# A change to a kernel

A Trainium2 kernel in Tile. Each change is traced through the code before it is run; then its result is given, and at the end why.

## The inputs

From the reference program:

~~~python
D_MODEL = 2048
BATCH = 1
SEQ = 256
DEPTH = 1
PLE_DIM = 256
MIX_WIDTH = D_MODEL
N_HEADS = 8
QK_NOPE_DIM = 128
QK_ROPE_DIM = 64
V_HEAD_DIM = 128
QK_HEAD_DIM = QK_NOPE_DIM + QK_ROPE_DIM
Q_LORA = 512
KV_LORA = 256
ATTN_WIDTH = N_HEADS * V_HEAD_DIM
ROPE_THETA = 10000.0
Q_BLOCK = 128
SSM_WIDTH = MIX_WIDTH - ATTN_WIDTH
SSM_GROUP = 16
SSM_GROUPS = SSM_WIDTH // SSM_GROUP
SSM_STATE = 64
DT_MIN = 1e-3
DT_MAX = 1e-1
N_IN = Q_LORA + KV_LORA + QK_ROPE_DIM + SSM_WIDTH
D_FF = int(math.ceil((8 * D_MODEL / 3) / 256) * 256)
EPS = 1e-6
kernel_name = "hybrid_mla_s5_parallel_heads"
_first_inputs = setup_inputs
_narrow_inputs = setup_inputs
~~~

The reference program's inputs, by name, type and shape:

~~~text
x: float32 [1, 256, 2048]
p: float32 [1, 1, 256, 256]
positions: int32 [1, 256]
g_mix_norm: float32 [1, 2048]
w_in: float32 [1, 2048, 1856]
g_q_lora: float32 [1, 512]
w_uq: float32 [1, 512, 1536]
g_kv_lora: float32 [1, 256]
w_ukv: float32 [1, 256, 2048]
g_q_head: float32 [1, 192]
g_k_head: float32 [1, 192]
lam_re: float32 [1, 64, 64]
lam_im: float32 [1, 64, 64]
log_dt: float32 [1, 64]
b_re: float32 [1, 64, 64, 16]
b_im: float32 [1, 64, 64, 16]
c_re: float32 [1, 64, 16, 64]
c_im: float32 [1, 64, 16, 64]
d_skip: float32 [1, 64, 16]
w_glu: float32 [1, 1024, 1024]
b_glu: float32 [1, 1024]
g_out_attn: float32 [1, 1024]
g_out_ssm: float32 [1, 1024]
w_o: float32 [1, 2048, 2048]
g_ffn_norm: float32 [1, 2048]
w_gate: float32 [1, 2048, 5632]
w_up: float32 [1, 2048, 5632]
w_down: float32 [1, 5632, 2048]
g_ple_norm: float32 [1, 2048]
w_ple_gate: float32 [1, 2048, 2048]
w_ple_proj: float32 [1, 256, 2048]
~~~

## The kernel

This version passes the check below. Parts that the changes do not touch are left out, as marked.

~~~python
import math
from collections import deque
from contextlib import ExitStack
import numpy as np
import concourse.bass as bass
import concourse.tile as tile
from concourse import mybir
from concourse._compat import with_exitstack
F32 = mybir.dt.float32
F32R = mybir.dt.float32r
I32 = mybir.dt.int32
AF = mybir.ActivationFunctionType
ALU = mybir.AluOpType
AX = mybir.AxisListType
D = 2048
TOK = 256
# ... lines 17 to 21 left out
MAGIC = 12582912.0
# ... lines 23 to 28 left out
SIN_SCALE = 6.283185
# ... lines 30 to 33 left out
class Slots:
# ... lines 35 to 45 left out
    def get(self, shape, name, dtype=F32):
        n = 0
        while True:
            t = self.try_get(shape, name, dtype)
            if t is not None:
                return t
            n += 1
            if n > 2000:
                raise RuntimeError(f"no slot for {name}: {self.held()}")
            yield None
    def get_n(self, n, shape, name, dtype=F32):
        k = 0
        while len(self.free) < n:
            k += 1
            if k > 2000:
                raise RuntimeError(f"no {n} slots for {name}: {self.held()}")
            yield None
        return [self.try_get(shape, name, dtype) for _ in range(n)]
    def put(self, *ts):
        for t in ts:
            tag, _ = self.own.pop(id(t))
            self.free.append(tag)
class Sched:
    SLACK = 2.5
    def __init__(self):
        self.tasks, self.flags = [], set()
        self.pe = self.dve = self.act = 0.0
    def add(self, gen, prio=1):
        if prio == 0:
            for v in gen:
                if v is None:
                    break
            else:
                return
        self.tasks.append([prio, gen])
        self.tasks.sort(key=lambda x: x[0])
# ... lines 82 to 95 left out
    def until(self, flag):
        n = 0
        while flag not in self.flags:
            self.step()
            self.pe += 1.0
            n += 1
            if n > 2000:
                raise RuntimeError(f"{flag} never comes")
class Weights:
    RAW, PART = 3, 4
    def __init__(self, nc, pool, sched):
        self.nc, self.pool, self.sched, self.chunks = nc, pool, sched, []
        self.raw, self.part, self.n_dma, self.n_split = {}, {}, 0, 0
        self.extra, self.native = {}, set()
    def block(self, w, k0, nk, c0, n):
        ids = []
        for k in range(k0, k0 + nk, 2):
            ids.append(len(self.chunks))
            self.chunks.append((w, k, c0, n))
        return ids
# ... lines 116 to 148 left out
        self.sched.pe = max(self.sched.pe, t)
# ... lines 150 to 157 left out
):
    nc = tc.nc
    V, A, T = nc.vector, nc.scalar, nc.tensor
    big = ctx.enter_context(tc.tile_pool(name="big", bufs=1))
    wts = ctx.enter_context(tc.tile_pool(name="wts", bufs=1))
    con = ctx.enter_context(tc.tile_pool(name="con", bufs=1))
    sml = ctx.enter_context(tc.tile_pool(name="sml", bufs=2))
    psa = ctx.enter_context(tc.tile_pool(name="psa", bufs=1, space=bass.MemoryType.PSUM))
    psb = ctx.enter_context(tc.tile_pool(name="psb", bufs=1, space=bass.MemoryType.PSUM))
    dram = ctx.enter_context(tc.tile_pool(name="scratch", bufs=1, space=bass.MemoryType.DRAM))
    S = Slots(big, [f"s{i}" for i in range(39)])
    PP = Slots(psb, [f"pp{i}" for i in range(4)])
# ... lines 170 to 187 stand in the diff
    blk["down"] = [W.block(w_down, 0, 44, 512 * b, 512) for b in range(4)]
    blk["ple"] = [W.block(w_ple_gate, 0, 16, 512 * b, 512) for b in range(4)]
    def wait_get(shape, name, dtype=F32):
        n = 0
        while True:
            t = S.try_get(shape, name, dtype)
            if t is not None:
                return t
            sched.step()
            sched.pe += 1.0
            n += 1
            if n > 2000:
                raise RuntimeError(f"no slot for {name}: {S.held()}")
    def wait_n(n, shape, name, dtype=F32):
        return [wait_get(shape, name, dtype) for _ in range(n)]
# ... lines 203 to 207 left out
    half_pi = con.tile([128, 1], F32, name="half_pi")
# ... lines 209 to 213 left out
    rx, rx2, fq, fq2, fk, fk2 = (stat(n, 2) for n in ("rx", "rx2", "fq", "fq2", "fk", "fk2"))
    r_a, r_s, r_f, r_p = (stat(n, 2) for n in ("r_a", "r_s", "r_f", "r_p"))
# ... lines 216 to 229 left out
        return any(a.tensor.name.startswith(("acc", "pp_")) for a in aps)
    def tt(o, a, b, op=ALU.mult):
        V.tensor_tensor(out=o, in0=a, in1=b, op=op)
        sched.dve += size(o) * 1.05e-3 + 0.1
    def ts(o, a, s1, s2=None, op0=ALU.mult, op1=ALU.add):
        V.tensor_scalar(out=o, in0=a, scalar1=s1, scalar2=s2, op0=op0, **({} if s2 is None else {"op1": op1}))
        sched.dve += size(o) * 0.55e-3 + 0.1
    def stt(o, a, s, b, op0=ALU.mult, op1=ALU.add):
        V.scalar_tensor_tensor(out=o, in0=a, scalar=s, in1=b, op0=op0, op1=op1)
        sched.dve += size(o) * 1.05e-3 + 0.1
    def act(o, i, f, **k):
        A.activation(out=o, in_=i, func=f, **k)
        sched.act += size(o) * 0.83e-3 + 0.19 + 0.09 * sum(n in k for n in ("accum_out",))
    def mm(o, a, b, start, stop):
        T.matmul(out=o, lhsT=a, rhs=b, start=start, stop=stop)
    def small(n):
        sched.pe += n
# ... lines 247 to 249 left out
        V.tensor_scalar(out=h, in0=v.bitcast(I32), scalar1=1, scalar2=None, op0=ALU.logical_shift_right)
        V.tensor_scalar(out=o.bitcast(I32), in0=h, scalar1=-1.0, scalar2=float(0x5F3759DF), op0=ALU.mult, op1=ALU.add)
        sched.dve += 0.6
        for _ in range(3):
# ... lines 254 to 256 left out
    def split(hi, lo, src, g=None):
# ... lines 258 to 263 left out
    def transpose(o, i, idt=None):
        T.transpose(out=o, in_=i, identity=ident if idt is None else idt)
        small(0.11)
# ... lines 267 to 278 left out
        return [psa.tile([128, 512], F32, tag="acc", bufs=4, name="acc") for _ in range(2)]
    def block(ids, lhs, need=None):
        accs = accs2()
        for i, cid in enumerate(ids):
            if need is not None:
                need(W.chunks[cid][1])
            chunk(cid, accs, lhs, i == 0, i == len(ids) - 1)
        return accs
    def pp_get(name):
        return PP.get([128, 512], "pp_" + name)
    def quarter(pt, i):
        return pt[:, i * 128:i * 128 + 128]
    def splits(*items):
        for hi, lo, src, g in items:
            if g is None:
                act(hi, src, AF.Copy)
            else:
                act(hi, src, AF.Copy, scale=g)
        yield None
        for hi, lo, src, g in items:
            if g is None:
                tt(lo, src, hi.bitcast(F32), ALU.subtract)
            else:
                stt(lo, src, g, hi.bitcast(F32), ALU.mult, ALU.subtract)
    st = {}
    def s5_params():
# ... lines 305 to 311 stand in the diff
        sub = [w[:, i] for w in ws for i in range(4)]
        lr, dt, xx, th, mg1, mgm, k1, r1, s1, c1, rm, sm, cm, prr, pri, tmp = sub
        zer = c1[:, :].rearrange("p (a b) -> p a b", b=64)[:, :, 0:48]
        nc.gpsimd.memset(zer, 0.0)
        nc.gpsimd.dma_start(out=kflat[:, 0:4, 0:48], in_=zer)
        nc.gpsimd.dma_start(out=kflat[:, 4:8, 0:48], in_=zer)
        NB = 160
        li = pr[:, 256:512]
        act(dt, pr[:, 512:768], AF.Exp)
        ts(lr, pr[:, 0:256], -1e-4, None, ALU.min)
# ... lines 322 to 349 left out
        act(cm, cm, AF.Sin, scale=-1.0, bias=half_pi)
# ... lines 351 to 359 left out
        V.reciprocal(out=den, in_=den)
        sched.dve += 1.0
        yield None
        ts(ar1, ar1, -1.0, None, ALU.add)
# ... lines 364 to 369 left out
        yield None
        tt(cre, cre, den)
        tt(cim, cim, t2, ALU.subtract)
        tt(prr, mgm, cm)
# ... lines 374 to 379 stand in the diff
        tt(t3, cim[:, :128], pri[:, :128])
        tt(tab[:, 1], cre[:, :128], pri[:, :128])
# ... lines 382 to 389 stand in the diff
        f4, f8 = lr[:, :32], lr[:, 32:64]
        kk = mg1
        ts(f4, rm[:, 224:256], INV_2PI)
        ts(f8, f4, 8.0, MAGIC, ALU.mult, ALU.add)
        ts(f8, f8, -MAGIC, None, ALU.add)
        stt(f8, f4, 8.0, f8, ALU.mult, ALU.subtract)
        V.tensor_copy(mg4[:, 0:32], mgm[:, 224:256])
        for f, t in ((f8, ta), (f4, tb)):
            t_ = t.rearrange("p (g a) -> p g a", a=8)
            tt(t_, f[:, :, None].to_broadcast([128, 32, 8]), a8c[:, None, :].to_broadcast([128, 32, 8]))
            ts(kk, t, MAGIC, -MAGIC, ALU.add, ALU.add)
            tt(t, t, kk, ALU.subtract)
# ... lines 402 to 436 stand in the diff
        br2, bi2 = (st["b2"][:, i].rearrange("p (g h) -> p g h", h=16) for i in range(2))
        cb = [c[:, 128:160, None].to_broadcast([128, 32, 16]) for c in (cre, cim)]
        e0, e1 = (et[:, 512 * i:512 * i + 512].rearrange("p (g h) -> p g h", h=16) for i in range(2))
        tt(e0, br2, cb[0])
        tt(e1, bi2, cb[1])
        yield 1
        for s in range(2):
            p = slice(64 * s, 64 * s + 64)
            tt(bb[0][p, :, 16 * s:16 * s + 16], e0[p], e1[p], ALU.subtract)
        yield 1
        tt(e0, bi2, cb[0])
        tt(e1, br2, cb[1])
        yield 1
        for s in range(2):
# ... lines 451 to 556 stand in the diff
                v = yield from S.get([128, 8, 2, 4, 16], "uv")
                i_ = acc[t].rearrange("p (r q i h) -> p q r i h", r=2, q=2, h=16)[:, ih]
                for j in range(4):
                    act(v[:, :, :, 3 - j, :].rearrange("p i r h -> p r i h"), i_, AF.Copy, scale=rxm[:, t, j:j + 1])
                yield None
                for i in range(8):
                    mm(pt[:, i * 64 + 32 * t:i * 64 + 32 * t + 32], v[:, i].rearrange("p r j h -> p (r j h)"),
                       st["sel"], True, True)
# ... lines 565 to 678 stand in the diff
        V.tensor_copy(pf, rt["pos"])
        for t in range(2):
            ts(ang[:, t], rt["invf"], pf[:, t:t + 1])
        ts(kq, ang, INV_2PI, MAGIC, ALU.mult, ALU.add)
        ts(kq, kq, -MAGIC, None, ALU.add)
        for c in (P1, P2, P3, P4):
            stt(ang, kq, -c, ang)
        ts(ang, ang, PI_F, -PI_F, ALU.min, ALU.max)
        yield None
        act(sn, ang, AF.Sin)
        act(co, ang, AF.Abs)
        act(co, co, AF.Sin, scale=-1.0, bias=half_pi)
        yield None
        for i, (g, tab) in enumerate(((0, co), (1, sn), (1, co), (0, sn), (2, co), (3, sn), (3, co), (2, sn))):
# ... lines 693 to 695 left out
    def rope(o, v, base, nh):
        rt = st["rope"]
        tb = [rt["tab"][:, base + i, :, None, :].to_broadcast([128, 2, nh, 32]) for i in range(4)]
        a, b = (rt["tmp"][:, i * 64 * nh:(i + 1) * 64 * nh].rearrange("p (t h d) -> p t h d", t=2, h=nh)
                for i in range(2))
        v1, v2, o1, o2 = v[:, :, :, 0:32], v[:, :, :, 32:64], o[:, :, :, 0:32], o[:, :, :, 32:64]
# ... lines 702 to 714 left out
    def z_task(name, n, nk, zh, zl, g0, acc, ssum, extra):
# ... lines 716 to 723 left out
        for i0 in range(0, nk, 2):
            pt = yield from pp_get("z")
# ... lines 726 to 769 left out
    def qkv_evac(b, acc, is_q):
        for t in range(2):
            if is_q:
                a3 = acc[t][:, 0:384].rearrange("p (h d) -> p h d", h=2)
                act(qs[b][:, 384 * t:384 * t + 384], acc[t][:, 0:384], AF.Copy)
                for d in range(2):
                    act(a3[:, d], a3[:, d], AF.Square, accum_out=ss_q[:, t, 2 * b + d:2 * b + d + 1])
            else:
                a3 = acc[t].rearrange("p (d e) -> p d e", d=2)
                act(ks_[b][:, 256 * t:256 * t + 256].rearrange("p (d e) -> p d e", d=2), a3[:, :, 0:128], AF.Copy)
                for d in range(2):
                    act(a3[:, d, 0:128], a3[:, d, 0:128], AF.Square, accum_out=ss_k[:, t, 2 * b + d:2 * b + d + 1])
# ... lines 782 to 788 stand in the diff
        krr = st["rope"]["krr"]
        qT, kT, rT = yield from S.get_n(3, [128, 2, 2, 256], "qkT", F32R)
        rope(qr, q[:, :, :, 128:192], 0, 2)
        yield 1
        tt(k, k, kn_s[:, :, hs, None].to_broadcast([128, 2, 2, 128]))
        tt(kr, krr[:, :, None, :].to_broadcast([128, 2, 2, 64]), kr_s[:, :, hs, None].to_broadcast([128, 2, 2, 64]))
# ... lines 795 to 797 left out
        for j, x_ in enumerate((q, k)):
            pt = yield from pp_get("qk")
            pts.append(pt)
# ... lines 801 to 807 left out
        pt = yield from pp_get("qk")
# ... lines 809 to 820 left out
    def head(b, d, qT, kT, rT, left):
# ... lines 822 to 855 left out
        V.reciprocal(out=sm, in_=sm)
# ... lines 857 to 877 left out
        oh, ol = st["o"]
# ... lines 879 to 901 left out
    def norm_task(xt, cb, ss, hi, lo, g0, flag):
        for t in range(2):
            pt = yield from pp_get("n")
            act(pt, xt(t, cb), AF.Square, accum_out=ss[:, cb, t:t + 1])
            PP.put(pt)
        for i0 in range(0, 4, 2):
            pt = yield from pp_get("n")
# ... lines 909 to 925 left out
    def tiles4(hi, lo, k0=0):
        def lhs(k, t):
            k -= k0
            s = slice(128 * t, 128 * t + 128)
            return hi[k // 4][:, k % 4, s], lo[k // 4][:, k % 4, s]
        return lhs
# ... lines 932 to 936 left out
    hh = wait_n(4, [128, 4, 256], "hh", F32R)
    hl = wait_n(4, [128, 4, 256], "hl", F32R)
    for q in range(4):
        for h in range(2):
            nc.sync.dma_start(out=xr[q][:, 2 * h:2 * h + 2, :], in_=xT[:, 4 * q + 2 * h:4 * q + 2 * h + 2, :])
            if q == 0:
                W.load_to(h)
        W.load_to(min(q + 1, 3))
    nc.gpsimd.dma_start(out=ident, in_=eye)
    rxm = stat("rxm", 2, 4)
    ms = con.tile([128, 36], F32, name="ms")
    nc.gpsimd.dma_start(out=ms, in_=sel)
    st["sel"], st["mk"] = ms[:, 0:32], ms[:, 32:36]
# ... lines 950 to 961 stand in the diff
                  "tmp": rs[:, 672:928]}
    wk_r = {n: rs[:, 672 + 64 * i:736 + 64 * i].rearrange("p (t d) -> p t d", t=2)
            for i, n in enumerate(("ang", "kq", "sn", "co"))}
    st["rope"].update(wk_r)
    st["rope"]["pos"] = rs[:, 928:930].bitcast(I32)
    st["rope"]["pf"] = rs[:, 930:932]
    nc.gpsimd.dma_start(out=st["rope"]["g"], in_=grope)
    nc.gpsimd.dma_start(out=st["rope"]["invf"], in_=ivf)
    nc.gpsimd.dma_start(out=st["rope"]["pos"], in_=pos)
    kr2 = con.tile([128, 2, 2, 64], F32, name="kr2")
    st["krraw"], st["rope"]["krr"] = kr2[:, 0], kr2[:, 1]
# ... lines 973 to 982 stand in the diff
            a, b = k // 4, k % 4
            split(hh[a][:, b], hl[a][:, b], xr[a][:, b], gc[:, G_MIX + k:G_MIX + k + 1])
    h_half(0)
    def setup_task():
        act(id_r, ident, AF.Copy)
        act(mask_r, cs[:, C_MASK:C_MASK + 128], AF.Copy)
        tt(gqk, gc[:, G_QN:G_QN + 1], gc[:, G_KN:G_KN + 1])
        ts(b_half, gc[:, B_GLU:B_GLU + 8], 0.5)
        ts(g_os, gc[:, G_OS:G_OS + 8], 0.5)
        yield 1
    lhs_h = tiles4(hh, hl)
    h_next = [1]
    def need_h(k):
        while h_next[0] < 8 and k + 2 >= 2 * h_next[0]:
            h_half(h_next[0])
            h_next[0] += 1
        if h_next[0] == 8:
            S.put(*xr)
            h_next[0] = 9
        if k == 4 and 9 != h_next[0] and "prm_on" not in sched.flags:
# ... lines 1003 to 1013 stand in the diff
            yield 1
        v = sml.tile([128, 2], F32, tag="fv", name="fv")
        tt(v, ss_x[:, 0], ss_x[:, 1], ALU.add)
        ts(v, v, 1.0 / D, EPS, ALU.mult, ALU.add)
        rsqrt(rx, v, 2)
# ... lines 1019 to 1040 stand in the diff
        sched.until("fk")
        for b in (2 * g, 2 * g + 1):
            ks_.append(wait_get([128, 1024], "k_tok"))
            vs.append(wait_get([128, 2, 2, 256], "v", F32R))
            qkv_evac(b, block(blk["ukv"][b], lhs_kv), False)
# ... lines 1046 to 1057 stand in the diff
        w, k, c0, n = W.chunks[blk["pp"][b][0]]
        raw = W.take(blk["pp"][b][0])[0]
        for kk in range(2):
            for t in range(2):
                mm(acc[t], pr32[:, kk, 128 * t:128 * t + 128], raw[:, kk], kk == 0, kk == 1)
            sched.pe += 1.75
            sched.step()
        pj = wait_get([128, 2, 512], "pj")
        for t in range(2):
            act(pj[:, t], acc[t], AF.Copy)
# ... lines 1068 to 1092 stand in the diff
    def glu_out(b, acc):
        for c in range(4):
            act(sg[b][:, c], acc[c][:, 0:256], AF.Tanh, scale=0.5, bias=b_half[:, 4 * b + c:4 * b + c + 1])
        yield None
        for c in range(4):
            stt(yf[b][:, c], sg[b][:, c], 1.0, yf[b][:, c], ALU.add, ALU.mult)
        yield None
        yield from splits(*((sh[b][:, c], sl[b][:, c], yf[b][:, c], g_os[:, 4 * b + c:4 * b + c + 1])
                            for c in range(4)))
        act(sg[b], yf[b], AF.Square)
        sched.flags.add(f"s{b}")
        yield None
        if b == 1:
# ... lines 1106 to 1113 left out
            ts(v, pp[:, 0:2], 0.25 / 1024.0, EPS, ALU.mult, ALU.add)
            PP.put(pp)
            rsqrt(r_s, v, 2)
            S.put(*sg)
            sched.flags.add("os")
    for b in range(2):
        acc = accs2() + accs2()
        ids = blk["glu"][b]
        for i, cid in enumerate(ids):
# ... lines 1123 to 1128 stand in the diff
                ah, al = yh[yk[0]][:, yk[1]], yl[yk[0]][:, yk[1]]
                for c in range(4):
                    o = acc[c][:, 0:256]
                    cc = slice(128 * c, 128 * c + 128)
                    mm(o, wh[:, kk, cc], ah, i == 0 and kk == 0, False)
                    mm(o, wh[:, kk, cc], al, False, False)
                    mm(o, wl[:, kk, cc], ah, False, i == len(ids) - 1 and kk == 1)
                sched.pe += 1.3
# ... lines 1137 to 1144 stand in the diff
    for b in range(4):
# ... lines 1146 to 1153 stand in the diff
    def gate_task(b):
        h = yield from S.get([128, 4, 256], "gh", F32R)
        l = yield from S.get([128, 4, 256], "gl", F32R)
        gh.append(h)
        gl.append(l)
        f2 = lambda a: a.rearrange("p k n -> p (k n)")
        for i0 in range(0, 4, 2):
            pt = yield from pp_get("g")
            for i in range(2):
                for t in range(2):
                    transpose(quarter(pt, 2 * i + t), wsg[b % 2][:, t, (i0 + i) * 128:(i0 + i) * 128 + 128])
            yield None
            yield from splits((f2(h[:, i0:i0 + 2]), f2(l[:, i0:i0 + 2]), pt, None))
# ... lines 1167 to 1170 left out
    for b in range(11):
        acc = block(blk["gu"][b][0], lhs_f, need_f if b == 0 else None)
# ... lines 1173 to 1176 left out
        acc = block(blk["gu"][b][1], lhs_f)
# ... lines 1178 to 1185 left out
    for b in range(4):
        ph.append(wait_get([128, 4, 256], "ph", F32R))
        pl.append(wait_get([128, 4, 256], "pl", F32R))
        acc = block(blk["down"][b], lhs_g, need_g)
# ... lines 1190 to 1201 left out
    for b in range(4):
        acc = block(blk["ple"][b], lhs_h2, need_p)
# ... lines 1204 to 1219 left out
def _layout(inp):
# ... lines 1221 to 1232 left out
    gr = np.stack([gq[128:160], gq[160:192], gk[128:160], gk[160:192]])
    a["grope"] = np.broadcast_to(gr[None], (128, 4, 32))
    prm = []
    for n in ("lam_re", "lam_im", "log_dt"):
        v = f(n)
        if v.ndim == 1:
            v = np.broadcast_to(v[:, None], (64, 64))
        v = v.reshape(2, 2, 16, 64)
        e = np.broadcast_to(v.transpose(1, 2, 0, 3)[:, None], (2, 4, 16, 2, 64)).reshape(128, 128)
        s = v.transpose(1, 3, 0, 2).reshape(128, 1, 32)
        prm.append(np.concatenate([e, np.broadcast_to(s, (128, 4, 32)).reshape(128, 128)], 1))
    a["prm"] = np.stack(prm, 1)
# ... lines 1245 to 1252 stand in the diff
    a["c2"] = np.stack([f(n).reshape(2, 2, 16, 16, 64).transpose(1, 4, 0, 2, 3).reshape(128, 512)
                        for n in ("c_re", "c_im")], 1)
# ... lines 1255 to 1261 stand in the diff
    inv = 1.0 / (np.float32(10000.0) ** (np.arange(0, 64, 2, dtype=np.float32) / np.float32(64.0)))
    a["ivf"] = np.broadcast_to(inv.astype(np.float32)[None], (128, 32))
    q = np.arange(128)
    a["sel"] = np.concatenate([q[:, None] // 4 == np.arange(32), q[:, None] % 4 == np.arange(4)], 1).astype(np.float32)
    for n in ("w_in", "w_uq", "w_ukv", "w_glu", "w_o", "w_gate", "w_up", "w_down", "w_ple_gate", "w_ple_proj"):
        a[n] = f(n)
    return a
def kernel(**inputs):
# ... lines 1270 to 1273 left out
    for name, v in _layout(inputs).items():
        v = np.ascontiguousarray(v)
        arrays[f"in_{name}_dram"] = v
        args.append(nc.dram_tensor(f"in_{name}_dram", v.shape, mybir.dt.from_np(v.dtype), kind="ExternalInput").ap())
    args.append(nc.dram_tensor("out_0_dram", (TOK, D), F32, kind="ExternalOutput").ap())
# ... lines 1279 to 1282 left out
~~~

## The check

Each version is built for the chip and then run in the instruction-level simulator with its race detector on. The run must end, and the outputs must be finite and agree with the reference within bounds. A version can fail by a data race, a semaphore race, a deadlock, NaN or inf, wrong values, a read of memory that it has not written, or a refusal by the build. The simulator fills memory that was never written with NaN and refuses most reads of bytes that still belong to an earlier tile. Tile gives a tile its slot at its first write; tiles of one tag take their slots in the order in which the code first writes them, while other ready work may be reordered; a deadlock over slots is found when the kernel is built.

## Change 1, to the kernel above

~~~diff
--- before.py
+++ after.py
@@ -170,18 +170,20 @@
     sched = Sched()
     W = Weights(nc, wts, sched)
     blk = {}
+    blk["u"] = [W.block(w_in, 0, 16, 832 + 512 * b, 512) for b in range(2)]
     blk["zq"] = W.block(w_in, 0, 16, 0, 512)
     blk["zkv"] = W.block(w_in, 0, 16, 512, 320)
     blk["uq"], blk["ukv"] = [], []
-    for g in range(2):
+    def qkv_blocks(g):
         blk["uq"] += [W.block(w_uq, 0, 4, 384 * b, 384) for b in (2 * g, 2 * g + 1)]
         blk["ukv"] += [W.block(w_ukv, 0, 2, 512 * b, 512) for b in (2 * g, 2 * g + 1)]
-    blk["u"] = [W.block(w_in, 0, 16, 832 + 512 * b, 512) for b in range(2)]
+    qkv_blocks(0)
     blk["pp"] = [W.block(w_ple_proj, 0, 2, 512 * b, 512) for b in range(4)]
     W.native.update(i for b in blk["pp"] for i in b)
+    blk["glu"] = [W.block(w_glu, 0, 8, 512 * b, 512) for b in range(2)]
+    qkv_blocks(1)
+    blk["wos"] = [W.block(w_o, 8, 8, 512 * b, 512) for b in range(4)]
     blk["woa"] = [W.block(w_o, 0, 8, 512 * b, 512) for b in range(4)]
-    blk["glu"] = [[W.block(w_glu, k, 2, 512 * b, 512)[0] for k in (0, 2, 4, 6)] for b in range(2)]
-    blk["wos"] = [W.block(w_o, 8, 8, 512 * b, 512) for b in range(4)]
     blk["gu"] = []
     for b in range(11):
         blk["gu"].append((W.block(w_gate, 0, 16, 512 * b, 512), W.block(w_up, 0, 16, 512 * b, 512)))
@@ -305,7 +307,6 @@
         pr = st["prm"]
         m = st["cs"][:, C_MEXP:C_MEXP + 256]
         a8c = st["cs"][:, C_A8:C_A8 + 8]
-        ddt = pr[:, 768:896].rearrange("p (i h) -> p i h", h=16)
         kpad = dram.tile([4, 2, 16, 8, 112], F32, name="kpad")
         kflat = kpad.rearrange("q s h i e -> (q s h) i e")
         ws = yield from S.get_n(4, [128, 4, 256], "wp")
@@ -374,6 +375,8 @@
         tt(cim, cim, den)
         tt(pri, mgm, sm)
         yield None
+        ddt = cm[:, 0:128].rearrange("p (i h) -> p i h", h=16)
+        nc.gpsimd.dma_start(out=ddt, in_=dd)
         tab = s1.rearrange("p (r n) -> p r n", r=2)
         t3, t4 = c1[:, :128], c1[:, 128:256]
         tt(tab[:, 0], cre[:, :128], prr[:, :128])
@@ -382,8 +385,8 @@
         tt(tab[:, 0], tab[:, 0], t3, ALU.subtract)
         tt(t4, cim[:, :128], prr[:, :128])
         tt(tab[:, 1], tab[:, 1], t4, ALU.add)
-        dtab = dram.tile([2, 128, 128], F32, name="dtab")
-        nc.gpsimd.dma_start(out=dtab.rearrange("r p n -> p r n"), in_=tab)
+        dtab = dram.tile([2, 2, 128, 64], F32, name="dtab")
+        nc.gpsimd.dma_start(out=dtab.rearrange("r q p n -> p r q n"), in_=tab.rearrange("p r (q n) -> p r q n", q=2))
         yield None
         keep = yield from S.get([128, 3, 256], "keep")
         ta, tb, mg4 = (keep[:, i] for i in range(3))
@@ -402,35 +405,7 @@
         st["keep"] = keep
         yield 1
         bc = st["c2"]
-        cr2, ci2 = (bc[:, i].rearrange("p (g h) -> p g h", h=16) for i in range(2))
-        pw = [q[:, 128:256].rearrange("p (l g) -> p g l", l=4)[:, :, :, None] for q in (prr, pri)]
         et = yield from S.get([128, 1024], "et")
-        ff = []
-        for rho in range(2):
-            g = slice(16 * rho, 16 * rho + 16)
-            fre = yield from S.get([128, 16, 64], "fre")
-            fim = yield from S.get([128, 16, 64], "fim")
-            ff.append((fre, fim))
-            act(fre[:, :, 0:16], cr2[:, g], AF.Copy)
-            act(fim[:, :, 0:16], ci2[:, g], AF.Copy)
-            shp = [128, 16, 3, 16]
-            crb, cib = (c[:, g, None, :].to_broadcast(shp) for c in (cr2, ci2))
-            ar, ai = (q[:, g, 0:3].to_broadcast(shp) for q in pw)
-            f0, f1 = (f[:, :, 16:64].rearrange("p g (l h) -> p g l h", l=3) for f in (fre, fim))
-            e = et[:, 0:768].rearrange("p (g l h) -> p g l h", g=16, l=3)
-            tt(f0, crb, ar)
-            yield 1
-            tt(e, cib, ai)
-            yield 1
-            tt(f1, crb, ai)
-            yield 1
-            tt(f0, f0, e, ALU.subtract)
-            yield 1
-            tt(e, cib, ar)
-            yield 1
-            tt(f1, f1, e, ALU.add)
-            yield 1
-        st["F"] = ff
         bb = yield from S.get_n(2, [128, 32, 32], "bb")
         for b_ in bb:
             nc.gpsimd.memset(b_, 0.0)
@@ -451,106 +426,111 @@
             p = slice(64 * s, 64 * s + 64)
             stt(bb[1][p, :, 16 * s:16 * s + 16], e0[p], -1.0, e1[p], ALU.mult, ALU.subtract)
         yield 1
-        S.put(st["b2"], bc, st["cs"], *ws)
+        S.put(st["b2"], st["cs"], st["prm"], et, *ws[:3])
+        st.update(bb=bb, dtab=dtab, kpad=kpad, kflat=kflat, ddt=ddt, ws3=ws[3],
+                  pw=[q[:, 128:256].rearrange("p (l g) -> p g l", l=4)[:, :, :, None] for q in (prr, pri)],
+                  cc=[bc[:, i].rearrange("p (g h) -> p g h", h=16) for i in range(2)])
         sched.flags.add("params")
+    def cmul(o0, o1, e, a, b):
+        tt(o0, a[0], b[0])
+        yield 1
+        tt(e, a[1], b[1])
+        yield 1
+        tt(o1, a[0], b[1])
+        yield 1
+        tt(o0, o0, e, ALU.subtract)
+        yield 1
+        tt(e, a[1], b[0])
+        yield 1
+        tt(o1, o1, e, ALU.add)
+        yield 1
+    def s5_tables(rho):
+        while "params" not in sched.flags:
+            yield None
+        dtab, kpad, kflat, ddt, bb = (st[n] for n in ("dtab", "kpad", "kflat", "ddt", "bb"))
+        tre, tim, bre, bim = yield from S.get_n(4, [128, 1024], "e")
+        for i, t in enumerate((tre, tim)):
+            src = bass.AP(tensor=dtab.tensor, offset=dtab.offset + (2 * i + rho) * 8192,
+                          ap=[[1024, 8], [0, 16], [1, 1024]])
+            nc.gpsimd.dma_start(out=t, in_=src)
+        for i, t in enumerate((bre, bim)):
+            nc.gpsimd.dma_start(out=t, in_=bE[:, i, rho * 1024:rho * 1024 + 1024])
+        fre, fim, et = yield from S.get_n(3, [128, 16, 64], "f")
+        g = slice(16 * rho, 16 * rho + 16)
+        shp = [128, 16, 3, 16]
+        act(fre[:, :, 0:16], st["cc"][0][:, g], AF.Copy)
+        act(fim[:, :, 0:16], st["cc"][1][:, g], AF.Copy)
+        f0, f1, e = (f[:, :, 16:64].rearrange("p g (l h) -> p g l h", l=3) for f in (fre, fim, et))
+        yield from cmul(f0, f1, e, [c[:, g, None, :].to_broadcast(shp) for c in st["cc"]],
+                        [q[:, g, 0:3].to_broadcast(shp) for q in st["pw"]])
         kp = yield from pp_get("k")
-        for g in range(32):
-            rho, i = g // 16, g % 16
+        hp = slice(64 * rho, 64 * rho + 64)
+        for i in range(16):
             ih, i8 = i // 8, i % 8
-            q = ih * 2 + rho
+            q = rho * 2 + ih
             o = kp[32 * q:32 * q + 32, i8 * 64:i8 * 64 + 64]
             for r in range(2):
-                T.matmul(out=o, lhsT=bb[r][:, g], rhs=ff[rho][r][:, i, :], start=(r == 0), stop=(r == 1),
+                T.matmul(out=o, lhsT=bb[r][:, 16 * rho + i], rhs=(fre, fim)[r][:, i, :], start=(r == 0), stop=(r == 1),
                          tile_position=(0, 32 * q))
             small(0.12)
-            if g % 8 == 7:
-                yield 1
-        yield None
-        kv = kp.rearrange("p (i e) -> p i e", i=8)
+        yield None
         ks = yield from S.get([128, 8, 64], "ks")
-        act(ks, kv, AF.Copy)
-        yield None
-        tt(ks[:, :, 0:16], ks[:, :, 0:16], ddt, ALU.add)
+        act(ks[hp], kp[hp].rearrange("p (i e) -> p i e", i=8), AF.Copy)
+        yield None
+        tt(ks[hp, :, 0:16], ks[hp, :, 0:16], ddt[hp], ALU.add)
         PP.put(kp)
-        nc.gpsimd.dma_start(out=kflat[:, :, 48:112], in_=ks)
-        S.put(ks, pr, *bb)
-        yield 1
-        ee = []
+        nc.gpsimd.dma_start(out=kflat[hp, :, 48:112], in_=ks[hp])
+        S.put(ks)
+        yield 1
+        ef = et.rearrange("p i e -> p (i e)")
+        ere, eim = yield from S.get_n(2, [128, 1024], "e")
+        yield from cmul(ere, eim, ef, (tre, tim), (bre, bim))
+        S.put(tre, tim, bre, bim, et)
+        mt = yield from S.get([128, 16, 64], "mt")
+        KS = 8 * 112
         for ih in range(2):
-            tre, tim, bre, bim, ere = yield from S.get_n(5, [128, 1024], "e")
-            for i, t in enumerate((bre, bim)):
-                nc.gpsimd.dma_start(out=t, in_=bE[:, i, ih * 1024:ih * 1024 + 1024])
-            for i, t in enumerate((tre, tim)):
-                src = bass.AP(tensor=dtab.tensor, offset=dtab.offset + i * 16384 + ih * 1024,
-                              ap=[[2048, 8], [0, 16], [1, 1024]])
-                nc.gpsimd.dma_start(out=t, in_=src)
-            yield None
-            yield None
-            yield None
-            tt(ere, tre, bre)
-            yield 1
-            tt(et, tim, bim)
-            yield 1
-            tt(tre, tre, bim)
-            yield 1
-            tt(ere, ere, et, ALU.subtract)
-            yield 1
-            tt(tim, tim, bre)
-            yield 1
-            tt(tre, tre, tim, ALU.add)
-            yield 1
-            S.put(tim, bre, bim)
-            ee.append((ere, tre))
-        st["E"] = ee
-        S.put(et)
-        mt = yield from S.get_n(2, [128, 8, 2, 64], "mt")
-        KS = 8 * 112
-        for rho in range(2):
-            for ih in range(2):
-                for s in range(2):
-                    off = ((ih * 2 + rho) * 2 + s) * 16 * KS
-                    src = bass.AP(tensor=kpad.tensor, offset=kpad.offset + off,
-                                  ap=[[16, 4], [KS, 16], [112, 8], [1, 64]])
-                    nc.gpsimd.dma_start(out=mt[ih][64 * s:64 * s + 64, :, rho, :], in_=src)
-        st["M"] = mt
-        yield 1
-    def rot_tables():
-        while "keep" not in st:
+            for s in range(2):
+                off = ((rho * 2 + ih) * 2 + s) * 16 * KS
+                src = bass.AP(tensor=kpad.tensor, offset=kpad.offset + off,
+                              ap=[[16, 4], [KS, 16], [112, 8], [1, 64]])
+                nc.gpsimd.dma_start(out=mt[64 * s:64 * s + 64, 8 * ih:8 * ih + 8, :], in_=src)
+        if rho == 1:
+            S.put(st["c2"], st["ws3"], *bb)
+        st["tab", rho] = mt, (ere, eim), (fre, fim)
+        sched.flags.add(f"tab{rho}")
+        yield 1
+    def rot_tables(rho):
+        while "params" not in sched.flags:
             yield None
         ta, tb, mg4 = (st["keep"][:, i] for i in range(3))
         ta, tb = (t.rearrange("p (g a) -> p g a", a=8) for t in (ta, tb))
-        rot = []
-        for rho in range(2):
-            g = slice(16 * rho, 16 * rho + 16)
-            cf, sf, dc = yield from S.get_n(3, [128, 1024], "rot")
-            d3 = dc.rearrange("p (g c) -> p g c", c=64)
-            act(d3, mg4[:, 16 * rho:16 * rho + 16, None].to_broadcast([128, 16, 64]), AF.Copy)
-            tt(sf.rearrange("p (g a b) -> p g a b", a=8, b=8), ta[:, g, :, None].to_broadcast([128, 16, 8, 8]),
-               tb[:, g, None, :].to_broadcast([128, 16, 8, 8]), ALU.add)
-            yield 1
-            ts(cf, sf, MAGIC, -MAGIC, ALU.add, ALU.add)
-            yield 1
-            tt(sf, sf, cf, ALU.subtract)
-            yield None
-            act(cf, sf, AF.Abs)
-            V.memset(d3[:, :, 0:1], 0.0)
-            yield 1
-            rot.append((cf, sf, dc))
-        yield None
-        for cf, sf, dc in rot:
-            act(cf, cf, AF.Sin, scale=-SIN_SCALE, bias=half_pi)
-            yield 1
-            act(sf, sf, AF.Sin, scale=SIN_SCALE)
-            yield 1
-        S.put(st["keep"])
-        st["rot"] = rot
+        g = slice(16 * rho, 16 * rho + 16)
+        cf, sf, dc = yield from S.get_n(3, [128, 1024], "rot")
+        d3 = dc.rearrange("p (g c) -> p g c", c=64)
+        act(d3, mg4[:, 16 * rho:16 * rho + 16, None].to_broadcast([128, 16, 64]), AF.Copy)
+        tt(sf.rearrange("p (g a b) -> p g a b", a=8, b=8), ta[:, g, :, None].to_broadcast([128, 16, 8, 8]),
+           tb[:, g, None, :].to_broadcast([128, 16, 8, 8]), ALU.add)
+        yield 1
+        ts(cf, sf, MAGIC, -MAGIC, ALU.add, ALU.add)
+        yield 1
+        tt(sf, sf, cf, ALU.subtract)
+        yield None
+        act(cf, sf, AF.Abs)
+        V.memset(d3[:, :, 0:1], 0.0)
+        yield 1
+        act(cf, cf, AF.Sin, scale=-SIN_SCALE, bias=half_pi)
+        act(sf, sf, AF.Sin, scale=SIN_SCALE)
+        yield 1
+        if rho == 1:
+            S.put(st["keep"])
+        st["rot", rho] = cf, sf, dc
+        sched.flags.add(f"rot{rho}")
     def u_task(s, acc):
         if s == 0:
             for t in range(2):
                 ts(rxm[:, t], st["mk"], rx[:, t:t + 1])
-        while "um" not in st:
-            st["um"] = yield from S.get_n(2, [128, 16, 64], "um")
-        um = st["um"]
+        um = yield from S.get([128, 16, 64], "um")
+        st["um", s] = um
         for ih in range(2):
             pt = yield from pp_get("u")
             for t in range(2):
@@ -565,114 +545,99 @@
                 small(0.6)
                 S.put(v)
             yield None
-            act(um[s][:, 8 * ih:8 * ih + 8].rearrange("p i c -> p (i c)"), pt, AF.Copy)
+            act(um[:, 8 * ih:8 * ih + 8].rearrange("p i c -> p (i c)"), pt, AF.Copy)
             PP.put(pt)
         sched.flags.add(f"um{s}")
-    def s5_main():
-        while "um1" not in sched.flags:
-            yield None
-        um = st["um"]
-        while "rot" not in st or "M" not in st:
-            yield None
-        mt, ee, ff, rot = st["M"], st["E"], st["F"], st["rot"]
-        wv = []
-        tm = yield from S.get_n(2, [128, 1024], "tm")
-        for rho in range(2):
-            cf, sf, dc = rot[rho]
-            wre, wim = yield from S.get_n(2, [128, 1024], "w")
-            wv.append((wre, wim))
-            for iq in range(4):
-                pv = yield from pp_get("v")
-                for i4 in range(4):
-                    i = 4 * iq + i4
-                    for s in range(2):
-                        for r in range(2):
-                            T.matmul(out=pv[64 * s:64 * s + 64, r * 256 + i4 * 64:r * 256 + i4 * 64 + 64],
-                                     lhsT=ee[i // 8][r][64 * s:64 * s + 64,
-                                                        (i % 8) * 128 + rho * 64:(i % 8) * 128 + rho * 64 + 64],
-                                     rhs=um[rho][64 * s:64 * s + 64, i, :], start=True, stop=True,
-                                     tile_position=(64 * s, 64 * s))
-                small(1.0)
-                yield None
-                h = slice(256 * iq, 256 * iq + 256)
-                vr, vi = pv[:, 0:256], pv[:, 256:512]
-                tt(wre[:, h], cf[:, h], vr)
-                tt(tm[0][:, h], sf[:, h], vi)
-                tt(wim[:, h], cf[:, h], vi)
-                tt(tm[1][:, h], sf[:, h], vr)
-                PP.put(pv)
-                yield 1
-            tt(wre, wre, tm[0], ALU.add)
+    def s5_half(rho):
+        while not {f"um{rho}", f"tab{rho}", f"rot{rho}"} <= sched.flags:
+            yield None
+        um = st["um", rho]
+        mt, ee, (fre, fim) = st["tab", rho]
+        cf, sf, dc = st["rot", rho]
+        wre, wim, *tm = yield from S.get_n(4, [128, 1024], "w")
+        for iq in range(4):
+            pv = yield from pp_get("v")
+            for i4 in range(4):
+                i = 4 * iq + i4
+                for s in range(2):
+                    p = slice(64 * s, 64 * s + 64)
+                    for r in range(2):
+                        T.matmul(out=pv[p, r * 256 + i4 * 64:r * 256 + i4 * 64 + 64],
+                                 lhsT=ee[r][p, i * 64:i * 64 + 64], rhs=um[p, i, :], start=True, stop=True,
+                                 tile_position=(64 * s, 64 * s))
+            small(1.0)
+            yield None
+            h = slice(256 * iq, 256 * iq + 256)
+            vr, vi = pv[:, 0:256], pv[:, 256:512]
+            tt(wre[:, h], cf[:, h], vr)
+            tt(tm[0][:, h], sf[:, h], vi)
+            tt(wim[:, h], cf[:, h], vi)
+            tt(tm[1][:, h], sf[:, h], vr)
+            PP.put(pv)
             yield 1
-            tt(wim, wim, tm[1], ALU.subtract)
+        tt(wre, wre, tm[0], ALU.add)
+        yield 1
+        tt(wim, wim, tm[1], ALU.subtract)
+        yield 1
+        S.put(*ee)
+        for w in (wre, wim):
+            V.tensor_tensor_scan(out=w, data0=dc, data1=w, initial=0.0, op0=ALU.mult, op1=ALU.add)
+            sched.dve += 1.2
             yield 1
-        for e in ee:
-            S.put(*e)
-        y3 = [[], [], []]
-        for rho in range(2):
-            cf, sf, dc = rot[rho]
-            wre, wim = wv[rho]
-            for w in (wre, wim):
-                V.tensor_tensor_scan(out=w, data0=dc, data1=w, initial=0.0, op0=ALU.mult, op1=ALU.add)
-                sched.dve += 1.2
-                yield 1
-            sre = yield from S.get([128, 16, 64], "sre")
-            sim = wre.rearrange("p (g c) -> p g c", c=64)
-            V.memset(sre[:, :, 0:1], 0.0)
-            wr_, wi_, c_, s_, t_ = (q.rearrange("p (g c) -> p g c", c=64)[:, :, 0:63] for q in (wre, wim, cf, sf, tm[0]))
-            o0, o1 = sre[:, :, 1:64], sim[:, :, 1:64]
-            tt(o0, c_, wr_)
-            yield 1
-            tt(t_, s_, wi_)
-            yield 1
-            tt(wi_, c_, wi_)
-            yield 1
-            tt(o0, o0, t_, ALU.subtract)
-            yield 1
-            tt(t_, s_, wr_)
-            yield 1
-            stt(o1, t_, -1.0, wi_, ALU.mult, ALU.subtract)
-            V.memset(sim[:, :, 0:1], 0.0)
-            yield 1
-            S.put(wim, cf, sf, dc)
-            fre, fim = ff[rho]
-            if rho == 0:
-                for lst, n, d in zip(y3, ("yf", "yh", "yl"), (F32, F32R, F32R)):
-                    lst += yield from S.get_n(2, [128, 4, 256], n, d)
-            for ih in range(2):
-                pf = yield from pp_get("y")
-                for i8 in range(8):
-                    i = 8 * ih + i8
-                    for s in range(2):
-                        p = slice(64 * s, 64 * s + 64)
-                        o = pf[p, i8 * 64:i8 * 64 + 64]
-                        T.matmul(out=o, lhsT=um[rho][p, i, :], rhs=mt[ih][p, i8, rho, :], start=True, stop=False,
+        sre = yield from S.get([128, 16, 64], "sre")
+        sim = wre.rearrange("p (g c) -> p g c", c=64)
+        V.memset(sre[:, :, 0:1], 0.0)
+        wr_, wi_, c_, s_, t_ = (q.rearrange("p (g c) -> p g c", c=64)[:, :, 0:63] for q in (wre, wim, cf, sf, tm[0]))
+        o0, o1 = sre[:, :, 1:64], sim[:, :, 1:64]
+        tt(o0, c_, wr_)
+        yield 1
+        tt(t_, s_, wi_)
+        yield 1
+        tt(wi_, c_, wi_)
+        yield 1
+        tt(o0, o0, t_, ALU.subtract)
+        yield 1
+        tt(t_, s_, wr_)
+        yield 1
+        stt(o1, t_, -1.0, wi_, ALU.mult, ALU.subtract)
+        V.memset(sim[:, :, 0:1], 0.0)
+        yield 1
+        S.put(wim, cf, sf, dc)
+        yf = yield from S.get([128, 4, 256], "yf")
+        yh, yl = yield from S.get_n(2, [128, 4, 256], "yhl", F32R)
+        for ih in range(2):
+            pf = yield from pp_get("y")
+            for i8 in range(8):
+                i = 8 * ih + i8
+                for s in range(2):
+                    p = slice(64 * s, 64 * s + 64)
+                    o = pf[p, i8 * 64:i8 * 64 + 64]
+                    T.matmul(out=o, lhsT=um[p, i, :], rhs=mt[p, i, :], start=True, stop=False,
+                             tile_position=(64 * s, 64 * s))
+                    for r, (a, f) in enumerate(((sre, fre), (sim, fim))):
+                        T.matmul(out=o, lhsT=a[p, i, :], rhs=f[p, i, :], start=False, stop=(r == 1),
                                  tile_position=(64 * s, 64 * s))
-                        for r, (a, f) in enumerate(((sre, fre), (sim, fim))):
-                            T.matmul(out=o, lhsT=a[p, i, :], rhs=f[p, i, :], start=False, stop=(r == 1),
-                                     tile_position=(64 * s, 64 * s))
-                small(3.0)
-                yield None
-                yg = yield from S.get([128, 4, 128], "yg")
-                act(yg.rearrange("p l (i h) -> p i l h", h=16), pf.rearrange("p (i l h) -> p i l h", i=8, l=4),
-                    AF.Gelu_apprx_tanh)
-                PP.put(pf)
-                yield None
-                pt = yield from pp_get("yt")
-                for l in range(4):
-                    transpose(quarter(pt, l), yg[:, l])
-                yield None
-                for s in range(2):
-                    act(y3[0][rho][:, 2 * s + ih].rearrange("p (c l) -> p c l", l=4),
-                        pt.rearrange("p (l s c) -> p s c l", l=4, s=2)[:, s], AF.Copy)
-                PP.put(pt)
-                S.put(yg)
-            S.put(sre, wre, fre, fim)
-            yield from splits((y3[1][rho], y3[2][rho], y3[0][rho], None))
-            st["y"] = y3
-            sched.flags.add(f"y{rho}")
-            yield 1
-        S.put(*tm, *um, *mt)
+            small(3.0)
+            yield None
+            yg = yield from S.get([128, 4, 128], "yg")
+            act(yg.rearrange("p l (i h) -> p i l h", h=16), pf.rearrange("p (i l h) -> p i l h", i=8, l=4),
+                AF.Gelu_apprx_tanh)
+            PP.put(pf)
+            yield None
+            pt = yield from pp_get("yt")
+            for l in range(4):
+                transpose(quarter(pt, l), yg[:, l])
+            yield None
+            for s in range(2):
+                act(yf[:, 2 * s + ih].rearrange("p (c l) -> p c l", l=4),
+                    pt.rearrange("p (l s c) -> p s c l", l=4, s=2)[:, s], AF.Copy)
+            PP.put(pt)
+            S.put(yg)
+        S.put(sre, wre, fre, fim, um, mt, *tm)
+        yield from splits((yh, yl, yf, None))
+        st["y", rho] = yf, yh, yl
+        sched.flags.add(f"y{rho}")
+        yield 1
     def rope_prep():
         rt = st["rope"]
         pf, ang, kq, sn, co = rt["pf"], rt["ang"], rt["kq"], rt["sn"], rt["co"]
@@ -782,7 +747,7 @@
                 v4 = vs[b].rearrange("p a t (d e) -> p a t d e", d=2)
                 split(v4[:, 0, t], v4[:, 1, t], a3[:, :, 128:256], fk[:, t:t + 1])
     def head_pair(b):
-        while f"norms{b // 2}" not in sched.flags or "params" not in sched.flags:
+        while f"norms{b // 2}" not in sched.flags:
             yield None
         q, qr, k, kr = pair_views(b)
         hs = slice(2 * b, 2 * b + 2)
@@ -950,12 +915,9 @@
     cs = wait_get([128, N_C], "cs")
     st["cs"] = cs
     nc.gpsimd.dma_start(out=cs, in_=cst)
-    pr = wait_get([128, 896], "prm")
+    pr = wait_get([128, 768], "prm")
     st["prm"] = pr
-    nc.gpsimd.dma_start(out=pr[:, 0:768], in_=prm.rearrange("p a b -> p (a b)"))
-    nc.gpsimd.dma_start(out=pr[:, 768:896], in_=dd.rearrange("p a b -> p (a b)"))
-    pr32 = wait_get([128, 2, 256], "pr32")
-    nc.gpsimd.dma_start(out=pr32, in_=pT)
+    nc.gpsimd.dma_start(out=pr, in_=prm.rearrange("p a b -> p (a b)"))
     rs = wait_get([128, 1024], "rope")
     st["rope"] = {"tab": rs[:, 0:512].rearrange("p (i t d) -> p i t d", i=8, t=2),
                   "g": rs[:, 512:640].rearrange("p (g d) -> p g d", g=4), "invf": rs[:, 640:672],
@@ -973,10 +935,10 @@
     xt_ = wait_n(2, [128, 2, 1024], "x_tok") if False else [wait_get([128, 1024], "x_tok") for _ in range(4)]
     b2t, c2t = wait_n(2, [128, 2, 512], "b2c2")
     st["b2"], st["c2"] = b2t, c2t
-    W.extra[7] = [(c2t, c2)]
-    W.extra[8] = [(b2t, b2)]
+    W.extra[10] = [(c2t, c2)]
+    W.extra[9] = [(b2t, b2)]
     for i in range(4):
-        W.extra[9 + i] = [(xt_[i], x[128 * (i // 2):128 * (i // 2) + 128, 1024 * (i % 2):1024 * (i % 2) + 1024])]
+        W.extra[5 + i] = [(xt_[i], x[128 * (i // 2):128 * (i // 2) + 128, 1024 * (i % 2):1024 * (i % 2) + 1024])]
     def h_half(q):
         for i in range(2):
             k = 2 * q + i
@@ -1003,11 +965,9 @@
             sched.flags.add("prm_on")
             sched.add(s5_params(), 3)
             sched.add(setup_task(), 2)
-    acc = block(blk["zq"], lhs_h, need_h)
     def x_stats():
-        yield None
-        yield None
-        yield None
+        while W.n_dma < 10:
+            yield None
         for i, xt in enumerate(xt_):
             act(xt, xt, AF.Square, accum_out=ss_x[:, i % 2, i // 2:i // 2 + 1])
             S.put(xt)
@@ -1019,22 +979,36 @@
         tt(rx2, rx, rx)
         sched.flags.add("rx")
         yield 1
+    sched.add(x_stats(), 0)
+    acc = block(blk["u"][0], lhs_h, need_h)
+    sched.until("rx")
+    sched.add(rot_tables(0), 2)
+    sched.add(s5_tables(0), 2)
+    sched.add(s5_half(0), 2)
+    sched.add(rot_tables(1), 3)
+    sched.add(s5_tables(1), 3)
+    sched.add(s5_half(1), 3)
+    sched.add(u_task(0, acc), 0)
+    acc = block(blk["u"][1], lhs_h)
+    sched.until("um0")
+    sched.add(u_task(1, acc), 0)
     zqh = wait_get([128, 4, 256], "zqh", F32R)
     zql = wait_get([128, 4, 256], "zql", F32R)
     zk = wait_get([128, 2, 2, 256], "zk", F32R)
+    acc = block(blk["zq"], lhs_h)
     sched.add(z_task("zq", 512, 4, zqh, zql, G_QL, acc, ss_z, False), 0)
-    sched.add(x_stats(), 1)
+    sched.until("um1")
     acc = block(blk["zkv"], lhs_h)
     sched.add(z_task("zkv", 320, 2, zk[:, 0], zk[:, 1], G_KVL, acc, ss_kv, True), 0)
+    S.put(*hh, *hl)
     sched.until("zq")
-    sched.until("rx")
     sched.until("rope")
     lhs_q = lambda k, t: (zqh[:, k, 128 * t:128 * t + 128], zql[:, k, 128 * t:128 * t + 128])
     lhs_kv = lambda k, t: (zk[:, 0, k, 128 * t:128 * t + 128], zk[:, 1, k, 128 * t:128 * t + 128])
     sched.until("zkv")
     sched.add(latent_norms(), 0)
     st["o"] = ([], [])
-    for g in range(2):
+    def qkv(g):
         for b in (2 * g, 2 * g + 1):
             qs.append(wait_get([128, 1024], "q_tok"))
             qkv_evac(b, block(blk["uq"][b], lhs_q), True)
@@ -1046,12 +1020,9 @@
         sched.add(head_norms(g), 0)
         for b in (2 * g, 2 * g + 1):
             sched.add(head_pair(b), 1)
-    S.put(zqh, zql, zk)
-    for b in range(2):
-        sched.add(u_task(b, block(blk["u"][b], lhs_h)), 0)
-    S.put(*hh, *hl)
-    sched.add(rot_tables(), 2)
-    sched.add(s5_main(), 1)
+    qkv(0)
+    pr32 = wait_get([128, 2, 256], "pr32")
+    nc.gpsimd.dma_start(out=pr32, in_=pT)
     pjd = dram.tile([4, 2, 128, 512], F32, name="pjd")
     for b in range(4):
         acc = accs2()
@@ -1068,25 +1039,8 @@
             nc.gpsimd.dma_start(out=pjd[b, t], in_=pj[:, t])
         S.put(pj)
     S.put(pr32)
-    sched.until("oa")
-    S.put(rs)
-    xs = [wait_n(2, [128, 1024], "xs") for _ in range(2)]
-    for t in range(2):
-        for h in range(2):
-            nc.gpsimd.dma_start(out=xs[t][h], in_=x[128 * t:128 * t + 128, 1024 * h:1024 * h + 1024])
-    def xv(t, cb):
-        return xs[t][cb // 2][:, 512 * (cb % 2):512 * (cb % 2) + 512]
-    def residual(acc, r, cb):
-        for t in range(2):
-            stt(xv(t, cb), acc[t], r[:, t:t + 1], xv(t, cb))
-    oh, ol = st["o"]
-    lhs_o = tiles4(oh, ol)
-    for b in range(4):
-        acc = block(blk["woa"][b], lhs_o)
-        residual(acc, r_a, b)
-    S.put(*oh, *ol)
     sched.until("y0")
-    yf, yh, yl = st["y"]
+    yf, yh, yl = ([st["y", 0][i]] for i in range(3))
     sg = wait_n(2, [128, 4, 256], "sg")
     sh = wait_n(2, [128, 4, 256], "sh", F32R)
     sl = wait_n(2, [128, 4, 256], "sl", F32R)
@@ -1123,6 +1077,9 @@
             w, k, c0, n = W.chunks[cid]
             if i == 2:
                 sched.until("y1")
+                if b == 0:
+                    for l, t in zip((yf, yh, yl), st["y", 1]):
+                        l.append(t)
             wh, wl = W.take(cid)
             for kk in range(2):
                 yk = (k + kk) // 4, (k + kk) % 4
@@ -1137,8 +1094,17 @@
                 sched.step()
         sched.add(glu_out(b, acc), 0)
     S.put(*yh, *yl)
-    fh = wait_n(4, [128, 4, 256], "fh", F32R)
-    fl = wait_n(4, [128, 4, 256], "fl", F32R)
+    qkv(1)
+    S.put(zqh, zql, zk)
+    xs = [wait_n(2, [128, 1024], "xs") for _ in range(2)]
+    for t in range(2):
+        for h in range(2):
+            nc.gpsimd.dma_start(out=xs[t][h], in_=x[128 * t:128 * t + 128, 1024 * h:1024 * h + 1024])
+    def xv(t, cb):
+        return xs[t][cb // 2][:, 512 * (cb % 2):512 * (cb % 2) + 512]
+    def residual(acc, r, cb):
+        for t in range(2):
+            stt(xv(t, cb), acc[t], r[:, t:t + 1], xv(t, cb))
     lhs_s = tiles4(sh, sl, 8)
     def need_s(k):
         sched.until(f"s{(k - 8) // 4}")
@@ -1146,8 +1112,18 @@
         acc = block(blk["wos"][b], lhs_s, need_s)
         sched.until("os")
         residual(acc, r_s, b)
+    S.put(*sh, *sl)
+    sched.until("oa")
+    S.put(rs)
+    oh, ol = st["o"]
+    lhs_o = tiles4(oh, ol)
+    fh = wait_n(4, [128, 4, 256], "fh", F32R)
+    fl = wait_n(4, [128, 4, 256], "fl", F32R)
+    for b in range(4):
+        acc = block(blk["woa"][b], lhs_o)
+        residual(acc, r_a, b)
         sched.add(norm_task(xv, b, ss_f, fh, fl, G_FFN, "hf"), 0)
-    S.put(*sh, *sl)
+    S.put(*oh, *ol)
     lhs_f = tiles4(fh, fl)
     wsg = wait_n(2, [128, 2, 512], "wsg")
     gh, gl = [], []
@@ -1245,8 +1221,8 @@
     be, b2 = [], []
     for n in ("b_re", "b_im"):
         v = f(n).reshape(2, 2, 16, 64, 16)
-        e = v.transpose(1, 4, 2, 0, 3)[:, None]
-        be.append(np.broadcast_to(e, (2, 4, 16, 16, 2, 64)).reshape(128, 2048))
+        e = v.transpose(1, 4, 0, 2, 3)[:, None]
+        be.append(np.broadcast_to(e, (2, 4, 16, 2, 16, 64)).reshape(128, 2048))
         b2.append(v.transpose(1, 3, 0, 2, 4).reshape(128, 512))
     a["bE"] = np.stack(be, 1)
     a["b2"] = np.stack(b2, 1)
@@ -1255,7 +1231,7 @@
     dsk = f("d_skip").reshape(2, 2, 2, 8, 16)
     dd = np.zeros((2, 2, 2, 16, 8, 16), np.float32)
     for h in range(16):
-        dd[:, :, :, h, :, h] = dsk.transpose(2, 0, 1, 3, 4)[:, :, :, :, h]
+        dd[:, :, :, h, :, h] = dsk.transpose(0, 2, 1, 3, 4)[:, :, :, :, h]
     a["dd"] = dd.reshape(128, 8, 16)
     a["cst"] = _constants()
     a["eye"] = np.eye(128, dtype=np.float32)
~~~

### Trace

1. The hunks in order.
- Block order: `u` moves first; `qkv_blocks(g)` is split around `pp` and `glu`; `wos` comes before `woa`.
- `s5_params`: `ddt` moves from `pr` to `cm[:, 0:128]`; `dtab` becomes `[2, 2, 128, 64]`; the F code leaves; the closing `S.put` changes.
- `cmul`, `s5_tables(rho)`, `rot_tables(rho)`, per-half `um` and `s5_half(rho)` replace the joint tasks.
- `head_pair` loses its wait on "params"; `pr` shrinks to 768; `pr32` loads later; the `W.extra` keys change.
- `x_stats` waits on `W.n_dma`; the main order becomes u, zq, zkv, qkv(0), pp, glu, qkv(1), wos, woa.
- Host: `bE` and `dd` are permuted.

2. Weight order. Chunks are made as u0 (0 to 7), u1, zq, zkv, uq 0 and 1, ukv 0 and 1, pp, glu 0 and 1, uq/ukv 2 and 3, wos, woa. The main code takes u0, u1, zq, zkv, then `qkv(0)` (two uq, two ukv), pp, glu, `qkv(1)`, wos, woa. The orders agree. `W.native` is filled after `pp` exists. The new glu ids cover k = 0, 2, 4, 6 as the four old calls did.

3. Are the bytes behind `ddt` free? `sub` puts `cm, prr, pri, tmp` in `ws[3]`. The last shown read of `cm` is `tt(prr, mgm, cm)`, traced before the DMA, so Tile orders the write after it. `S.put(..., *ws[:3])` keeps `ws[3]`, which holds `ddt` and the two `pw` sources. It is returned as `st["ws3"]` only at rho = 1. `pr` can go at the end of params, because nothing reads its columns 768:896 any more.

4. `dtab`. The host gives `tab` partitions (s j i), 2·4·16 = 128, and free (rho n). The DMA stores r, rho, p, n, with r stride 16384 and rho stride 8192. The read offset `(2 * i + rho) * 8192` matches. Dimension `[1024, 8]` steps 16 partitions of 64, so each row of 1024 is (i n). `[0, 16]` repeats over h. For r = 1, rho = 1 the read starts at 24576 and ends at 32768, the size of the tile. Nothing runs out of bounds.

5. `bE`. `v` is (rho, s, i, n, h). `transpose(1, 4, 0, 2, 3)` gives (s, h, rho, i, n), broadcast over j. Partition is (s j h) and free is (rho i n). The slice `rho * 1024` takes (i n), as in `tre`. `cmul` gives tre·bre − tim·bim and tre·bim + tim·bre, the old products. The consumer `ee[r][p, i * 64:i * 64 + 64]` has K = (j h) = 64 and M = n = 64, against `um[p, i, :]`.

6. The kernel table. `q = rho * 2 + ih`: rho 0 writes PSUM partitions 0 to 63, rho 1 writes 64 to 127, and `hp` selects the same. Is anything read outside `hp`? The ACT copy, the `ddt` add and the `kflat` DMA all use `[hp]`, so no unwritten half is touched. `dd` is now (rho, ih, s, h, i8, h'), which agrees with 32·q + 16·s + h. In PSUM each column group runs r = 0 with start and then r = 1 before the next group starts. The Trainium skill's PSUM page says `first_mm` clears bits, not data, so finished columns survive.

7. `mt`. The offset uses `((rho * 2 + ih) * 2 + s) * 16 * KS`, the same q. Windows are 16j to 16j + 64, at most 112, inside one row. The zero columns 0:48 were written in params for all 128 rows. The destination `mt[64 * s:..., 8 * ih:...]` over four DMAs fills the whole tile, and `mt[p, i, :]` reads it with i = 8ih + i8.

8. F. `f0, f1, e` view columns 16:64 and the ACT copies fill 0:16, so `fre` and `fim` are complete before their matmuls. `et` is reused as flat scratch; `cmul` writes all of `ef` before reading it. It goes back with `tre, tim, bre, bim`. `fre` and `fim` stay until `s5_half` ends.

9. Can rho 1 return `c2`, `ws3` and `bb` while rho 0 still needs them? Both wait for "params"; rho 0 has priority 2 and rho 1 priority 3, with identical slot requests. The body of `Sched.step` is left out, but `add` sorts by priority, so the printed lines favour rho 0. The same holds for `keep`.

10. Does x arrive before `x_stats` reads it? Keys 5 to 8 carry x, and the loop holds until `W.n_dma` reaches 10. Reading the keys as chunk numbers, loads 5 to 8 are issued by then. The start-up `W.load_to` calls name at most 3, so key 5 is not passed early. Can `sched.until("rx")` starve? It sits after eight chunks and `until` takes no weight, so the ring must run at least two loads ahead. `RAW, PART = 3, 4` suggests that it does; the deciding lines are left out. `b2` (key 9) and `c2` (key 10) are read late in params and after it, many DVE operations past the start at k = 4; the printed lines do not prove the margin.

11. Accumulator tiles, four buffers. u0 takes two, u1 two; zq starts after `until("um0")`, zkv after `until("um1")`. `glu_out` makes all its PSUM reads before its first yield, and runs that far inside `add`. The evacuations in `qkv` are inline. No old `acc` is read after its buffer is retaken.

12. Slots, 39. Before params ends: xr 4, hh/hl 8, cs, pr and rs 3, x 4, b2/c2 2, ws 4, keep, et, bb 2 = 29. After params, with xr and x gone: hh/hl 8, rs, c2, ws3, keep, bb 2 = 14. Adding um 2, zq/zk 3, both tables 14 and both rots 6 gives 39; `keep` then returns. That is tight for `ks` and the two `e` tiles. However, past `um1` the main code waits for no table before `S.put(*hh, *hl)` frees 8, so it unblocks. Later demand from heads is partly unseen.

13. The wait removed from `head_pair`. Its printed reads come from q, k, `krr`, norms, rope scratch and the rope tables `rt["tab"]`, and the main code runs `sched.until("rope")` before `qkv(0)`. `rs` is put only after "oa", after the last pair. `setup_task` writes its constants at priority 2, ahead of params at 3, so `cs` is read before its put.

14. The tail. `yf, yh, yl` begin with half 0 and gain half 1 at i == 2 of b == 0, after `until("y1")`; index 1 is first used there. `xs` is loaded before the wos residual, and `norm_task` now follows woa, so it sees both additions.

15. Weighing. Layout, host and lifetime changes agree throughout. The riskiest new access is `x_stats` reading the x tiles; `while W.n_dma < 10` closes it. The remaining risk is slot pressure or a starved `until`, both resting on unseen lines. The forecast is a pass.

Verdict before the run: it passes the check (chance of passing: 77 in 100).

### Result

The version passed the check.

## Why change 1 passed

A near version read memory that it had not written, or went out of bounds:

~~~text
RuntimeError: Attempt to read data for sbuf tensor x_tok_148 (id: 56) accessed memory that's uninitialized
~~~

From that version to this one:

~~~diff
--- before.py
+++ after.py
@@ -967,4 +967,6 @@
             sched.add(setup_task(), 2)
     def x_stats():
+        while W.n_dma < 10:
+            yield None
         for i, xt in enumerate(xt_):
             act(xt, xt, AF.Square, accum_out=ss_x[:, i % 2, i // 2:i // 2 + 1])
~~~

The easiest place to break was the first read of the x tiles. Their loads are queued under `W.extra[5 + i]`, so they are issued as the weight stream advances, while `x_stats` is a task that `sched.add(x_stats(), 0)` starts before `block(blk["u"][0], lhs_h, need_h)`. At priority 0, `add` runs the generator at once up to its first `None`. The line that holds it back is `while W.n_dma < 10:` with `yield None`: keys 5 to 8 lie below ten, so, if keys count issued loads, all four x DMAs are traced before `act(xt, xt, AF.Square, ...)`.

The near version lacks just these two lines. There the generator reaches the `act` inside `add`, when the printed start-up calls of `W.load_to` name at most 3. The read of an x tile is then traced before its DMA, and Tile can only order accesses in the order traced, so no wait is made. The message, on `x_tok_148`, reports exactly this: uninitialized memory read from an SBUF tensor named x_tok. The deciding rule comes from the message and the code.

On a chip. No chip run of this version is shown, and a pass in the simulator leaves that open.

The trace in hindsight. The forecast was right. Step 10 decided it: it picked out `while W.n_dma < 10`, and step 15 named it as the riskiest access; the near run confirms the hazard. Step 12 understates in "That is tight for `ks` and the two `e` tiles": by its own count one slot of 39 is free once `keep` returns, enough for a `ks` but not for the two `ere`/`eim` tiles of a half, which must then wait for other slots to be returned. Step 11 is false in "`glu_out` makes all its PSUM reads before its first yield": only its reads of `acc` come that early, and for b == 1 the printed `ts(v, pp[:, 0:2], ...)` reads a PSUM tile from `PP` after later yields; its conclusion about `acc` still holds. The pass settles its doubt about slots, and those in step 10 about `until("rx")` and the b2/c2 margin, for this build and simulator run. Steps 9, 10 and 12 rested on left-out lines of `Sched.step`, `Weights` and the heads.

To carry over. When a task is started earlier than the loads it reads, and those loads are issued by a counter elsewhere, check that the task waits until the counter has passed every one of them, since the DMA must be traced before the read.
